# A change to a kernel

A Trainium2 kernel in Tile. Each change is traced through the code before it is run; then its result is given, and at the end why.

## The inputs

From the reference program:

~~~python
D_MODEL = 1024
BATCH = 1
SEQ = 256
DEPTH = 2
MEM_LEN = 256
D_FF = 2816
LN_EPS = 1e-5
RMS_EPS = 1e-6
ROPE_THETA = 10000.0
DEEPNORM_ALPHA = (2 * DEPTH) ** 0.25
DEEPNORM_BETA = (8 * DEPTH) ** -0.25
Q_BLOCK = 128
NEG_INF = -1e30
N_BRANCHES = 4
GMLP_CHUNK = 128
GMLP_GROUPS = 4
GMLP_WIDTH = 512
GMLP_GROUP_DIM = GMLP_WIDTH // GMLP_GROUPS
CONV_WIDTH = 512
CONV_K = 3
MLA_HEADS = 8
MLA_Q_RANK = 256
MLA_KV_RANK = 128
MLA_NOPE = 64
MLA_ROPE = 32
MLA_V = 64
NSA_HEADS = 8
NSA_KV_GROUPS = 2
NSA_HPG = NSA_HEADS // NSA_KV_GROUPS
NSA_DIM = 64
NSA_KV_WIDTH = NSA_KV_GROUPS * NSA_DIM
CMP_BLOCK = 32
CMP_STRIDE = 16
SLC_BLOCK = 64
SLC_TOPK = 8
WINDOW = 512
XATTN_HEADS = 4
XATTN_DIM = 128
IN_SPLITS = (GMLP_WIDTH, GMLP_WIDTH,
             CONV_WIDTH, CONV_WIDTH, CONV_WIDTH,
             MLA_Q_RANK, MLA_KV_RANK, MLA_ROPE,
             NSA_HEADS * NSA_DIM) + (NSA_KV_WIDTH,) * 6 + (NSA_HEADS * 3,) + (D_MODEL,) * N_BRANCHES
IN_WIDTH = sum(IN_SPLITS)
~~~

The reference program's inputs, by name, type and shape:

~~~text
x: float32 [1, 256, 1024]
mem: float32 [1, 256, 1024]
ffn1_w1: float32 [2, 1024, 2816]
ffn1_w3: float32 [2, 1024, 2816]
ffn1_w2: float32 [2, 2816, 1024]
ln1_g: float32 [2, 1024]
ln1_b: float32 [2, 1024]
w_in: float32 [2, 1024, 8376]
b_in: float32 [2, 8376]
gmlp_ln_g: float32 [2, 512]
gmlp_ln_b: float32 [2, 512]
gmlp_ws: float32 [2, 4, 128, 128]
gmlp_bs: float32 [2, 4, 128]
gmlp_wout: float32 [2, 512, 1024]
conv_w: float32 [2, 3, 512]
conv_wout: float32 [2, 512, 1024]
mla_qnorm_g: float32 [2, 256]
mla_kvnorm_g: float32 [2, 128]
mla_wuq: float32 [2, 256, 768]
mla_wukv: float32 [2, 128, 1024]
mla_wout: float32 [2, 512, 1024]
nsa_pe_k: float32 [2, 32, 64]
nsa_pe_v: float32 [2, 32, 64]
nsa_wcmp_k: float32 [2, 32, 64, 64]
nsa_wcmp_v: float32 [2, 32, 64, 64]
nsa_wout: float32 [2, 512, 1024]
w_o: float32 [2, 1024, 1024]
ln2_g: float32 [2, 1024]
ln2_b: float32 [2, 1024]
xattn_wq: float32 [2, 1024, 512]
xattn_wk: float32 [2, 1024, 512]
xattn_wv: float32 [2, 1024, 512]
xattn_wo: float32 [2, 512, 1024]
ln3_g: float32 [2, 1024]
ln3_b: float32 [2, 1024]
ffn2_w1: float32 [2, 1024, 2816]
ffn2_w3: float32 [2, 1024, 2816]
ffn2_w2: float32 [2, 2816, 1024]
ln4_g: float32 [2, 1024]
ln4_b: float32 [2, 1024]
~~~

## The kernel

This version passes the check below. Parts that the changes do not touch are left out, as marked.

~~~python
import math
from contextlib import ExitStack
import numpy as np
import concourse.bass as bass
import concourse.tile as tile
from concourse import mybir
F32 = mybir.dt.float32
F32R = mybir.dt.float32r
I32 = mybir.dt.int32
AF = mybir.ActivationFunctionType
ALU = mybir.AluOpType
AX = mybir.AxisListType
PSUM = bass.MemoryType.PSUM
P = 128
D = 1024
SEQ = 256
MEM = 256
DEPTH = 2
FF = 2816
LN_EPS = 1e-5
RMS_EPS = 1e-6
ALPHA = (2 * DEPTH) ** 0.25
NEG = -1e30
NT = SEQ // P
KD = D // P
HEADS = 8
NCMP = 15
SPLITS = [("u", 512), ("v", 512), ("cb", 512), ("cc", 512), ("ch", 512), ("qlat", 256), ("kvlat", 128),
          ("krope", 32), ("nq", 512), ("nkc", 128), ("nvc", 128), ("nks", 128), ("nvs", 128), ("nkw", 128),
          ("nvw", 128), ("ngate", 24), ("ga", 1024), ("gb", 1024), ("gc", 1024), ("gd", 1024)]
OFF = {}
_o = 0
for _n, _w in SPLITS:
    OFF[_n] = (_o, _o + _w)
    _o += _w
IN_WIDTH = _o
def _in_columns():
    r = lambda n: np.arange(*OFF[n])
    nq = r("nq").reshape(2, 4, 64).transpose(1, 0, 2).reshape(-1)
    gate = r("ngate").reshape(2, 4, 3)
    gate = np.concatenate([gate[:, :, 0].T.reshape(-1), gate[:, :, 1].reshape(-1), gate[:, :, 2].reshape(-1)])
    groups = [("za", [nq]), ("zb", [r("nks"), r("nkw"), r("nkc"), r("nvc")]),
              ("zc", [r("qlat"), r("kvlat"), r("krope")]), ("zd", [r("nvs"), r("nvw"), gate]),
              ("v", [r("v")]), ("u", [r("u")]), ("cc", [r("cc")]), ("ch", [r("ch")]), ("cb", [r("cb")]),
              ("ga", [r("ga")]), ("gb", [r("gb")]), ("gc", [r("gc")]), ("gd", [r("gd")])]
    cols, where, o = [], {}, 0
    for n, parts in groups:
        c = np.concatenate(parts)
        where[n] = (o, len(c))
        cols.append(c)
        o += len(c)
    return np.concatenate(cols), where
IN_COLS, ZW = _in_columns()
TURNED = ("u", "cc", "ch", "cb")
BCOLS = np.concatenate([np.arange(ZW[n][0], ZW[n][0] + 512) for n in TURNED])
WOUT_ROWS = np.arange(512).reshape(2, 4, 64).transpose(1, 0, 2).reshape(-1)
def _rope(pos, dim):
    inv = np.float32(10000.0) ** (-(np.arange(0, dim, 2, dtype=np.float32) / np.float32(dim)))
    ang = pos.astype(np.float32)[:, None] * inv[None, :].astype(np.float32)
    c, s = np.cos(ang), np.sin(ang)
    return np.concatenate([c, c], -1), np.concatenate([-s, s], -1)
def _constants():
    parts, where, o = [], {}, 0
    def put(name, a):
        nonlocal o
        a = np.asarray(a, np.float32)
        full = np.zeros((P, int(np.prod(a.shape[1:]))), np.float32)
        full[: a.shape[0]] = a.reshape(a.shape[0], -1)
        where[name] = (o, full.shape[1])
        parts.append(full)
        o += full.shape[1]
    i = np.arange(P)
    put("ident", np.eye(P))
    put("mhalf", np.full((P, 1), -0.5))
    put("cmask", np.where(i[None, :] <= i[:, None], 0.0, NEG))
    put("tri", i[:, None] <= i[None, :])
    pos = np.arange(SEQ)
    for nm, dim in (("rm", 32), ("rn", 64)):
        c, s = _rope(pos, dim)
        put(nm + "c", c.reshape(NT, P, dim).transpose(1, 0, 2))
        put(nm + "s", s.reshape(NT, P, dim).transpose(1, 0, 2))
    end = np.arange(NCMP) * 16 + 31
    valid = (end[None, :] <= pos[:, None]).reshape(NT, P, NCMP).transpose(1, 0, 2)
    put("cmpmask", np.where(valid, 0.0, NEG))
    put("cmpvalid", valid)
    sel = np.zeros((94, 4, 2, NCMP))
    for g in range(2):
        for n in range(NCMP):
            sel[64 + g * NCMP + n, :, g, n] = 1.0
    put("sel", sel)
    blk = np.zeros((4, 2, NCMP, 4, 2))
    for j in range(4):
        for g in range(2):
            blk[j, g, :, j, g] = 1.0
    put("blk", blk.reshape(120, 8))
    bd = np.zeros((2, 64, 2, NCMP))
    bd[0, :, 0] = 1.0
    bd[1, :, 1] = 1.0
    put("bd", bd.reshape(P, 30))
    c, s = _rope(np.tile(end, 2), 64)
    put("rcc", c)
    put("rcs", s)
    return np.concatenate(parts, 1), where
CONSTS, CW = _constants()
WEIGHTS = ["ffn1_w1", "ffn1_w3", "ffn1_w2", "w_in", "gmlp_wout", "conv_wout", "mla_wuq", "mla_wukv", "mla_wout",
           "nsa_wout", "w_o", "xattn_wq", "xattn_wk", "xattn_wv", "xattn_wo", "ffn2_w1", "ffn2_w3", "ffn2_w2"]
WSHAPE = {"ffn1_w1": (D, FF), "ffn1_w3": (D, FF), "ffn1_w2": (FF, D), "w_in": (D, IN_WIDTH),
          "gmlp_wout": (512, D), "conv_wout": (512, D), "mla_wuq": (256, 768), "mla_wukv": (128, 1024),
          "mla_wout": (512, D), "nsa_wout": (512, D), "w_o": (D, D), "xattn_wq": (D, 512), "xattn_wk": (D, 512),
          "xattn_wv": (D, 512), "xattn_wo": (512, D), "ffn2_w1": (D, FF), "ffn2_w3": (D, FF), "ffn2_w2": (FF, D)}
WTOTAL = DEPTH * sum(a * b for a, b in WSHAPE.values())
ROWS = {"ln1_g": D, "ln1_b": D, "ln2_g": D, "ln2_b": D, "ln3_g": D, "ln3_b": D, "ln4_g": D, "ln4_b": D,
        "b_in": IN_WIDTH, "gmlp_ln_g": 512, "gmlp_ln_b": 512, "gmlp_bs": 512, "mla_qnorm_g": 256, "mla_kvnorm_g": 128}
ROW_OFF = {}
# ... lines 115 to 118 left out
ROW_TOTAL = _o
SMALL = {"ws": 512, "bcol": 16, "cw": 12, "pek": 16, "pev": 16, "wck": 1024, "wcv": 1024}
SM_OFF = {}
# ... lines 122 to 125 left out
SM_TOTAL = _o
BRANCHES = (("a", "gmlp_wout"), ("b", "conv_wout"), ("d", "nsa_wout"), ("c", "mla_wout"))
RAW_BUFS = 4
RING_BUFS = 8
SA_BUFS = 24
SF_BUFS = 17
ORDERS = ["lunNcM12".replace("Nc", "cN"), "nlucNM12", "nclu1NM2", "nlc1uNM2", "lnuc1N2M", "nlc1NuM2", "l1uncNM2", "lnc1uMN2"]
ORDER = 5
POOLB = "bd"
MPRI = 600
X1PRI = 800
WPRI = 400
DEFER = 3
WARM = 10
class Build:
    def __init__(self, ctx, tc, aps):
# ... lines 142 to 144 left out
        pool = lambda n, **k: ctx.enter_context(tc.tile_pool(name=n, bufs=1, **k))
        self.p = pool("p")
        self.ps = pool("ps", space=PSUM)
# ... lines 148 to 150 left out
        self.cst = self.p.tile([P, CONSTS.shape[1] - P], F32, name="cst")
        self.ident = self.p.tile([P, P], F32, name="ident")
        self.xh = self.p.tile([P, NT, KD, P], F32R, name="xh")
        self.xl = self.p.tile([P, NT, KD, P], F32R, name="xl")
    def nm(self, s):
        self.uid += 1
        return f"{s}_{self.uid}"
    def c(self, name, rows=P):
        o, w = CW[name]
        o -= P
        return self.cst[:rows, o:o + w]
    def s(self, name, cols=512, dt=F32):
        t = self.p.tile([P, 512], dt, name=self.nm(name), tag="s" + self.stream,
                        bufs=SA_BUFS if self.stream == "a" else SF_BUFS)
        return t[:, :cols] if cols != 512 else t
    def tiny(self, name, cols=1, dt=F32):
        t = self.p.tile([P, 16], dt, name=self.nm(name), tag="tiny" + self.stream, bufs=24 if self.stream == "a" else 16)
        return t[:, :cols]
    def par(self, name, cols):
        return self.p.tile([P, cols], F32, name=self.nm(name), tag="par_" + name, bufs=1)
    def acc(self):
        return self.ps.tile([P, 512], F32, name=self.nm("acc"), tag="acc", bufs=3)
    def oacc(self):
        return self.ps.tile([P, 512], F32, name=self.nm("oacc"), tag="oacc", bufs=1)
    def tr(self):
        if self.stream == "f":
            return self.acc()
        return self.ps.tile([P, 512], F32, name=self.nm("tr"), tag="tr", bufs=2)
    def att(self):
        return self.ps.tile([P, 512], F32, name=self.nm("att"), tag="att", bufs=2)
    def row(self, name, l, o, w, dst):
        base = l * ROW_TOTAL + ROW_OFF[name] + o
        self.nc.sync.dma_start(dst, self.a["rows"][0:1, base:base + w].to_broadcast([P, w]))
    def small(self, name, l, dst, c0=0, w=None):
        w = w or SMALL[name]
        o = l * SM_TOTAL + SM_OFF[name] + c0
        self.nc.sync.dma_start(dst, self.a["small"][:, o:o + w])
    def unit(self, W, l, k0, nk, c0, w):
        nc = self.nc
        self.plan.append((W, l, k0, nk, c0, w))
        n = nk * w
        with self.tc.high_priority(offset=WPRI):
            src = self.a["wflat"][self.woff:self.woff + P * n].rearrange("(p f) -> p f", p=P)
            self.woff += P * n
            kp = max(1, 1024 // w)
            steps = [(k, min(kp, nk - k)) for k in range(0, nk, kp)]
            if self.woff == P * n:
                steps = [(0, 1), (1, 1)] + steps[1:]
            pieces = {}
            for k, kn in steps:
                m = kn * w
                raw = self.p.tile([P, 1024], F32, name=self.nm("raw"), tag="raw", bufs=RAW_BUFS)
                nc.sync.dma_start(raw[:, :m], src[:, k * w:k * w + m])
                hi = self.p.tile([P, 1024], F32R, name=self.nm("wh"), tag="wh", bufs=RING_BUFS)
                lo = self.p.tile([P, 1024], F32R, name=self.nm("wl"), tag="wl", bufs=RING_BUFS)
                nc.scalar.copy(hi[:, :m], raw[:, :m])
                nc.vector.tensor_sub(lo[:, :m], raw[:, :m], hi[:, :m])
                for i in range(kn):
                    pieces[k + i] = hi, lo, i
        def get(k, n0, n1):
            hi, lo, r = pieces[k]
            return hi[:, r * w + n0:r * w + n1], lo[:, r * w + n0:r * w + n1]
        return nk, get
    def mm3(self, out, ah, al, bh, bl, start, stop):
        mm = self.nc.tensor.matmul
        mm(out, ah, bh, start=start, stop=False, skip_group_check=True)
        mm(out, ah, bl, start=False, stop=False, skip_group_check=True)
        mm(out, al, bh, start=False, stop=stop, skip_group_check=True)
    def cols(self, W, l, c0, w, kt):
        nk = min(kt, max(1, 2048 // w))
        if w == 416 or w == 280:
            nk = 4
        ks = list(range(0, kt, nk))
        return [self.unit(W, l, k, e - k, c0, w) for k, e in zip(ks, ks[1:] + [kt])]
    def group(self, out, src, units, n0, n1):
        kt = sum(u[0] for u in units)
        i = 0
        for nk, get in units:
            for k in range(nk):
                ah, al = src(i)
                bh, bl = get(k, n0, n1)
                self.mm3(out, ah, al, bh, bl, i == 0, i == kt - 1)
                i += 1
                if i == DEFER:
                    self.flush()
    def flush(self, all=False):
        while self.later:
            self.later.pop(0)()
            if not all:
                break
    def split(self, ps, hi, lo, scale=1.0):
        nc = self.nc
        if scale == 1.0:
            nc.scalar.copy(hi, ps)
            nc.vector.tensor_sub(lo, ps, hi)
        else:
            nc.scalar.activation(hi, ps, AF.Copy, scale=scale)
            nc.vector.scalar_tensor_tensor(lo, ps, scale, hi, op0=ALU.mult, op1=ALU.subtract)
    def pair(self, name, src):
        h, lo = self.s(name + "h", dt=F32R), self.s(name + "l", dt=F32R)
        self.split(src, h, lo)
        return h, lo
    def transposes(self, srcs, rows=P, part=P):
        t = self.tr()
        for i, s in enumerate(srcs):
            self.nc.tensor.transpose(t[:rows, i * part:(i + 1) * part], s, self.ident[:part, :part])
        return t
    def big(self, t):
        return self.xh[:, t], self.xl[:, t]
    def both(self, k):
        return self.xh[:, :, k, :], self.xl[:, :, k, :]
    def to_xT(self, t, x, scale=1.0):
        h, lo = self.big(t)
        for q in range(2):
            ps = self.transposes([x[:, (4 * q + i) * P:(4 * q + i + 1) * P] for i in range(4)])
            pv = ps.rearrange("p (k t) -> p k t", k=4)
            self.split(pv, h[:, 4 * q:4 * q + 4, :], lo[:, 4 * q:4 * q + 4, :], scale)
        return lambda k: (h[:, k, :], lo[:, k, :])
    def rstd(self, var, scale, eps):
        nc = self.nc
        y, v = self.tiny("rstd"), self.tiny("var")
        nc.vector.tensor_scalar(v, var, scale, eps, op0=ALU.mult, op1=ALU.add)
        nc.gpsimd.tensor_tensor(y, v, self.c("mhalf"), op=ALU.pow)
        return y
    def stats(self, x, n):
        nc = self.nc
        h = n // 512
        st = self.p.tile([P, 2, 6], F32, name=self.nm("st"), tag="st", bufs=4)
        for i in range(h):
            nc.vector.bn_stats(st[:, i, :], x[:, i * 512:(i + 1) * 512])
        mv = self.tiny("mv", 2)
        nc.vector.bn_aggr(mv, st[:, :h, :])
        return mv
    def ln_params(self, which, l):
        nc = self.nc
        g = self.p.tile([P, D], F32, name=self.nm("lng"), tag="lng", bufs=1)
        b = self.p.tile([P, D], F32, name=self.nm("lnb"), tag="lnb", bufs=1)
        self.row(f"ln{which}_g", l, 0, D, g)
        self.row(f"ln{which}_b", l, 0, D, b)
        return g, b
    def layer_norm(self, t, accs, g, b, last=False):
        with self.tc.high_priority():
            return self._layer_norm(t, accs, g, b, last)
    def _layer_norm(self, t, accs, g, b, last):
        nc = self.nc
        x = self.x[t]
        st = self.p.tile([P, 2, 6], F32, name=self.nm("st"), tag="st", bufs=4)
# ... lines 298 to 360 left out
                def back(h=h, hh=hh, hl=hl, w=w):
                    ps = self.transposes([h[:, i * P:(i + 1) * P] for i in range(w // P)])
                    self.split(ps[:, :w], hh, hl)
                self.later.append(back)
        g, b = self.ln_params(lnw, l)
        def src(t, k):
            return tuple(z[:, (k % 4) * P:(k % 4 + 1) * P] for z in hT[t, k // 4])
        out = self.wide(w2, l, FF // P, src, (1,) * 8 + (3,))
        self.xT = [self.layer_norm(t, out[t], g, b, last) for t in range(NT)]
    def z(self, l, names, evac):
# ... lines 371 to 377 left out
        for t in range(NT):
            for n, w, u, bias in us:
                a = self.acc()
                self.group(a[:, :w], self.xT[t], u, 0, w)
                evac(n, t, a[:, :w], bias)
    def turned(self, W, l, c0, evac, src, units=None):
        us = units or self.cols(W, l, c0, 512, KD)
        for b in range(2):
            a = self.acc()
            for f in range(2):
                i = 0
                for nk, get in us:
                    for k in range(nk):
                        o = (2 * b + f) * P
                        self.mm3(a[:, f * SEQ:(f + 1) * SEQ], *get(k, o, o + P), *src(i), i == 0, i == KD - 1)
                        i += 1
                        if i == DEFER:
                            self.flush()
            evac(b, a)
    def rope(self, out, x, cos, sin, heads, half, rows=P):
        nc = self.nc
        n = heads * 2 * half
        t1, t2 = self.s("r1", n)[:rows], self.s("r2", n)[:rows]
        v1 = t1.rearrange("p (h d) -> p h d", h=heads)
        v2 = t2.rearrange("p (h d) -> p h d", h=heads)
        bc = lambda a: a[:, None, :].to_broadcast([rows, heads, a.shape[1]])
        nc.vector.tensor_mul(v1, x, bc(cos))
        nc.vector.tensor_mul(v2[:, :, :half], x[:, :, half:], bc(sin[:, :half]))
        nc.vector.tensor_mul(v2[:, :, half:], x[:, :, :half], bc(sin[:, half:]))
        nc.vector.tensor_add(out, v1, v2)
    def softmax(self, ps, heads, keys, scale, mask_at, gate=None):
        nc = self.nc
        n = heads * keys
        v = ps[:, :n].rearrange("p (h k) -> p h k", h=heads)
        if mask_at is not None:
            m = self.c("cmask")[:, None, :].to_broadcast([P, heads, P])
            nc.vector.tensor_add(v[:, :, mask_at:mask_at + P], v[:, :, mask_at:mask_at + P], m)
        mx = self.tiny("mx", heads)
        nc.vector.reduce_max(mx, v, axis=AX.X)
        nm = self.tiny("nm", heads)
        nc.vector.tensor_scalar(nm, mx, -scale, None, op0=ALU.mult)
        e = self.s("e", n)
        sm = self.tiny("sm", heads)
        for h in range(heads):
            nc.scalar.activation(e[:, h * keys:(h + 1) * keys], ps[:, h * keys:(h + 1) * keys], AF.Exp,
                                 bias=nm[:, h:h + 1], scale=scale, accum_out=sm[:, h:h + 1])
        r = self.tiny("r", heads)
        nc.vector.reciprocal(r, sm)
        if gate is not None:
            r2 = self.tiny("rg", heads)
            nc.vector.tensor_mul(r2, r, gate)
            r = r2
        ev = e.rearrange("p (h k) -> p h k", h=heads)
        nc.vector.tensor_mul(ev, ev, r[:, :, None].to_broadcast([P, heads, keys]))
        return e
    def attention(self, t, qT, kT, vT, scale, start, last, place, side, gate=None):
        nc = self.nc
        nk = (t + 1) * P
        per = 512 // nk
        banks = [0, 4] if t == 0 else [0, 4, 2, 6]
        for b in range(0, len(banks), 2):
            pair = banks[b:b + 2]
            pss = [self.att() for _ in pair]
            for i in range(per):
                for s in range(t + 1):
                    for h0, ps in zip(pair, pss):
                        nc.tensor.matmul(ps[:, i * nk + s * P:i * nk + (s + 1) * P], qT(h0 + i), kT(h0 + i, s),
                                         start=True, stop=True, skip_group_check=True)
            pTs = []
            for h0, ps in zip(pair, pss):
                e = self.softmax(ps, per, nk, scale, t * P, None if gate is None else gate[:, h0:h0 + per])
                pt = self.transposes([e[:, i * P:(i + 1) * P] for i in range(4)])
                pTs.append(self.s("pT"))
                nc.scalar.copy(pTs[-1], pt)
            jobs = [(h0 + i, s, pT[:, (i * (t + 1) + s) * P:(i * (t + 1) + s + 1) * P])
                    for h0, pT in zip(pair, pTs) for s in range(t + 1) for i in range(per)]
            sides = [[j for j in jobs if side(j[0]) == x] for x in range(2)]
            for h, s, p in (j for two in zip(*sides) for j in two):
                nc.tensor.matmul(place(h), vT(h, s), p, start=s == 0 and start(h), stop=last and s == t,
                                 skip_group_check=True)
    def nsa_prepare(self, S):
        nc = self.nc
        qT, kT, gate = {}, {}, {}
        for t in range(NT):
            q = S["za", t]
            qv = q.rearrange("p (h d) -> p h d", h=8)
            self.rope(qv, qv, self.c("rnc").rearrange("p (t d) -> p t d", t=NT)[:, t],
                      self.c("rns").rearrange("p (t d) -> p t d", t=NT)[:, t], 8, 32)
            k = S["zb", t]
            kv = k[:, :256].rearrange("p (h d) -> p h d", h=4)
            self.rope(kv, kv, self.c("rnc").rearrange("p (t d) -> p t d", t=NT)[:, t],
                      self.c("rns").rearrange("p (t d) -> p t d", t=NT)[:, t], 4, 32)
            ps = self.transposes([q[:, j * P:(j + 1) * P] for j in range(4)])
            qT[t] = self.s("qT")
            nc.scalar.copy(qT[t], ps)
            ps = self.transposes([k[:, j * P:(j + 1) * P] for j in range(2)])
            kT[t] = self.s("kT", 256)
            nc.scalar.copy(kT[t], ps[:, :256])
            gt = self.p.tile([P, 24], F32, name=self.nm("gate"), tag="gate", bufs=2)
            nc.scalar.activation(gt, S["zd", t][:, 256:280], AF.Tanh, scale=0.5)
            nc.vector.tensor_scalar(gt, gt, 0.5, 0.5, op0=ALU.mult, op1=ALU.add)
            gate[t] = gt
        return qT, kT, gate
    def nsa_attention(self, S, qT, kT, gate, kc, vrep):
        nc = self.nc
        scale = 64 ** -0.5
        o = {}
        for t in range(NT):
            ob = self.oacc()
            qv = qT[t].rearrange("p (j t) -> p j t", j=4)
            obv = ob.rearrange("p (j t) -> p j t", j=4)
            hq = lambda h: qv[(h // 4) * 64:(h // 4) * 64 + 64, h % 4, :]
            place = lambda h: obv[(h // 4) * 64:(h // 4) * 64 + 64, h % 4, :]
            for br in range(2):
                hk = lambda h, s: kT[s][(h // 4) * 64:(h // 4) * 64 + 64, br * P:(br + 1) * P]
                hv = lambda h, s: S["zd", s][:, br * P + (h // 4) * 64:br * P + (h // 4) * 64 + 64]
                self.attention(t, hq, hk, hv, scale, lambda h: br == 0 and h % 4 == 0, False, place,
                               lambda h: h // 4, gate[t][:, 8 + 8 * br:16 + 8 * br])
            ps = self.att()
            for j in range(4):
                nc.tensor.matmul(ps[:, j * 30:(j + 1) * 30], qv[:, j, :], kc, start=True, stop=True,
                                 skip_group_check=True)
            v = ps[:, :120].rearrange("p (h n) -> p h n", h=8)
            cm = self.c("cmpmask").rearrange("p (t n) -> p t n", t=NT)[:, t][:, None, :].to_broadcast([P, 8, NCMP])
            cv = self.c("cmpvalid").rearrange("p (t n) -> p t n", t=NT)[:, t][:, None, :].to_broadcast([P, 8, NCMP])
            e = self.s("ec", 120)
            ev = e.rearrange("p (h n) -> p h n", h=8)
            nc.vector.tensor_add(ev, v, cm)
            mx = self.tiny("mx", 8)
            nc.vector.reduce_max(mx, ev, axis=AX.X)
            nc.vector.tensor_sub(ev, ev, mx[:, :, None].to_broadcast([P, 8, NCMP]))
            nc.scalar.activation(e, e, AF.Exp, scale=scale)
            sm = self.tiny("sm", 8)
# ... lines 511 to 525 left out
    def compress(self, S):
        nc = self.nc
        parts = []
        for i, (nmw, nmp) in enumerate((("wck", "pek"), ("wcv", "pev"))):
            pe = S[nmp]
            kc = self.s("kc2")
            kv = kc.rearrange("p (g t) -> p g t", g=2)
            ps = self.tr()
            pv = ps.rearrange("p (g t) -> p g t", g=2)
            for t in range(NT):
                for g in range(2):
                    src = S["zb", t][:, 256 + i * P + g * 64:256 + i * P + (g + 1) * 64]
                    for par in range(2):
                        nc.tensor.matmul(pv[par * 64:(par + 1) * 64, g, t * P:(t + 1) * P], src, self.ident,
                                         start=True, stop=True, skip_group_check=True)
            nc.scalar.copy(kv[:64], pv[:64])
            nc.scalar.copy(kv[64:, :, :SEQ - 1], pv[64:, :, 1:])
            kcp = self.s("kcp", 480)
            kpv = kcp.rearrange("p (l g n) -> p l g n", l=16, g=2)
            for g in range(2):
                b = kv[:, g, :]
                src = bass.AP(tensor=b.tensor, offset=b.offset, ap=[b.ap[0], [2, 16], [16, NCMP]])
                nc.vector.tensor_add(kpv[:, :, g, :], src, pe[:, :, None].to_broadcast([P, 16, NCMP]))
            parts.append((kcp, S[nmw]))
        po = self.att()
        for k in range(16):
            for i, (kcp, w) in enumerate(parts):
                nc.tensor.matmul(po[64 * i:64 * i + 30, :64], kcp[:, k * 30:(k + 1) * 30],
                                 w[k // 8][:, k % 8 * 64:(k % 8 + 1) * 64], start=k == 0, stop=k == 15,
                                 skip_group_check=True)
        c = self.s("cmp", P)
        kr = self.s("kraw", 64)[:30]
        nc.scalar.copy(kr, po[:30, :64])
        nc.scalar.copy(c[64:94, :64], po[64:94, :64])
        cv = c[:30].rearrange("p (u d) -> p u d", u=2)
        self.rope(cv[:, 0:1, :], kr[:, None, :], self.c("rcc", 30), self.c("rcs", 30), 1, 32, rows=30)
        nc.vector.tensor_copy(cv[:, 1, :], cv[:, 0, :])
        pt = self.tr()
        nc.tensor.transpose(pt[:, :30], c[:30], self.ident[:30, :30])
        kcT = self.s("kcT", 30)
        nc.vector.tensor_mul(kcT, pt[:, :30], self.c("bd"))
        pr = self.tr()
        nc.tensor.matmul(pr[:120, :64], self.c("sel", 94)[64:], c[64:94, :64], start=True, stop=True,
                         skip_group_check=True)
        vr = self.s("vrep")[:120]
        nc.vector.tensor_mul(vr.rearrange("p (h d) -> p h d", h=8),
                             pr[:120, None, :64].to_broadcast([120, 8, 64]),
                             self.c("blk", 120)[:, :, None].to_broadcast([120, 8, 64]))
        return kcT, vr
    def mla_latents(self, S):
        nc = self.nc
        qg = S["qg"]
        latT = {}
        kpe = {}
        for t in range(NT):
            z = S["zc", t]
            sq = self.s("sq", 384)
            ss = self.tiny("ss", 2)
            for i, (a, b) in enumerate(((0, 256), (256, 384))):
                nc.scalar.activation(sq[:, a:b], z[:, a:b], AF.Square, accum_out=ss[:, i:i + 1])
                r = self.rstd(ss[:, i:i + 1], 1.0 / (b - a), RMS_EPS)
                nc.vector.scalar_tensor_tensor(z[:, a:b], z[:, a:b], r, qg[:, a:b], op0=ALU.mult, op1=ALU.mult)
            ps = self.transposes([z[:, i * P:(i + 1) * P] for i in range(3)])
            h, lo = self.s("lh", 384, F32R), self.s("ll", 384, F32R)
            self.split(ps[:, :384], h, lo)
            latT[t] = (h, lo)
            kp = self.s("kpe", 32)
            self.rope(kp[:, None, :], z[:, None, 384:416], self.c("rmc").rearrange("p (t d) -> p t d", t=NT)[:, t],
                      self.c("rms").rearrange("p (t d) -> p t d", t=NT)[:, t], 1, 16)
            kpe[t] = kp
        return latT, kpe
    def mla_up(self, l, latT, kpe):
        nc = self.nc
        uq = self.unit("mla_wuq", l, 0, 2, 0, 768)
        ukv = self.unit("mla_wukv", l, 0, 1, 0, 1024)
        qT, kT, V = {}, {}, {}
        for t in range(NT):
            h, lo = latT[t]
            cos = self.c("rmc").rearrange("p (t d) -> p t d", t=NT)[:, t]
            sin = self.c("rms").rearrange("p (t d) -> p t d", t=NT)[:, t]
            V[t] = self.s("mv")
            for half in range(2):
                a = self.att()
                self.group(a[:, :384], lambda k: (h[:, k * P:(k + 1) * P], lo[:, k * P:(k + 1) * P]), [uq],
                           half * 384, half * 384 + 384)
                q = self.s("mq", 384)
                nc.scalar.copy(q, a[:, :384])
                qv = q.rearrange("p (h d) -> p h d", h=4)
                self.rope(qv[:, :, 64:], qv[:, :, 64:], cos, sin, 4, 16)
                ps = self.transposes([qv[:, i, :] for i in range(4)], rows=96)
                qT[t, half] = self.s("mqT")[:96]
                nc.scalar.copy(qT[t, half], ps[:96])
                a = self.att()
                self.group(a, lambda k: (h[:, 256:], lo[:, 256:]), [ukv], half * 512, half * 512 + 512)
                av = a.rearrange("p (h d) -> p h d", h=4)
                k = self.s("mk", 384)
                kv = k.rearrange("p (h d) -> p h d", h=4)
                nc.scalar.copy(kv[:, :, :64], av[:, :, :64])
                nc.vector.tensor_copy(V[t].rearrange("p (h d) -> p h d", h=8)[:, half * 4:half * 4 + 4, :],
                                      av[:, :, 64:])
                nc.vector.tensor_copy(kv[:, :, 64:], kpe[t][:, None, :].to_broadcast([P, 4, 32]))
                ps = self.transposes([kv[:, i, :] for i in range(4)], rows=96)
                kT[t, half] = self.s("mkT")[:96]
                nc.scalar.copy(kT[t, half], ps[:96])
        return qT, kT, V
    def mla_attention(self, qT, kT, V):
        nc = self.nc
        o = {}
        for t in range(NT):
            ob = self.oacc()
            obv = ob.rearrange("p (j t) -> p j t", j=4)
            sl = lambda h: slice((h % 4) * P, (h % 4 + 1) * P)
            self.attention(t, lambda h: qT[t, h // 4][:, sl(h)], lambda h, s: kT[s, h // 4][:, sl(h)],
                           lambda h, s: V[s][:, h * 64:(h + 1) * 64], 96 ** -0.5, lambda h: h < 2, True,
                           lambda h: obv[(h % 2) * 64:(h % 2) * 64 + 64, h // 2, :], lambda h: h % 2)
            o[t] = self.pair("oC", ob)
        return o
    def gmlp(self, l, S):
        nc = self.nc
        g, b, ws, bs = S["gg"], S["gb"], S["ws"], S["bs"]
        wv = ws.rearrange("p (g t) -> p g t", g=4)
        nc.vector.tensor_mul(wv, wv, self.c("tri")[:, None, :].to_broadcast([P, 4, P]))
        out = {}
        for t in range(NT):
            v = S["v", t]
            mv = self.stats(v, 512)
            r = self.rstd(mv[:, 1:2], 1.0, LN_EPS)
            nc.vector.scalar_tensor_tensor(v, v, mv[:, 0:1], g, op0=ALU.subtract, op1=ALU.mult)
            nc.vector.scalar_tensor_tensor(v, v, r, b, op0=ALU.mult, op1=ALU.add)
        sp = {}
        def spatial(j):
            ps = self.acc()
            for i in range(2):
                f = 2 * j + i
                for t in range(NT):
                    nc.tensor.matmul(ps[:, (i * NT + t) * P:(i * NT + t + 1) * P], S["v", t][:, f * P:(f + 1) * P],
                                     ws[:, f * P:(f + 1) * P], start=True, stop=True, skip_group_check=True)
            sp[j] = self.s("sp")
            r = bs[:, j * 2 * P:(j + 1) * 2 * P].rearrange("p (i q) -> p i q", i=2)
            nc.vector.tensor_add(sp[j].rearrange("p (i t q) -> p i t q", i=2, t=NT),
                                 ps.rearrange("p (i t q) -> p i t q", i=2, t=NT),
                                 r[:, :, None, :].to_broadcast([P, 2, NT, P]))
        def gated(j, a):
            for i in range(2):
                sl = slice(i * SEQ, (i + 1) * SEQ)
                nc.vector.scalar_tensor_tensor(sp[j][:, sl], a[:, sl], self.bias("u", 2 * j + i), sp[j][:, sl],
                                               op0=ALU.add, op1=ALU.mult)
            out[j] = self.pair("ya", sp[j])
        for j in range(2):
            spatial(j)
        self.turned("w_in", l, ZW["u"][0], gated, self.both)
        return out
    def bias(self, name, f):
        c = TURNED.index(name) * 4 + f
        return self.bcol[:, c:c + 1]
    def conv(self, l, S):
# ... lines 682 to 684 left out
        z = self.p.tile([P, 4, SEQ + 2], F32, name=self.nm("zpT"), tag="zpT", bufs=1)
        nc.vector.memset(z[:, :, 0:2], 0.0)
        def first(j, a):
            cc[j] = self.s("cc")
            for i in range(2):
                sl = slice(i * SEQ, (i + 1) * SEQ)
                nc.scalar.activation(cc[j][:, sl], a[:, sl], AF.Identity, bias=self.bias("cc", 2 * j + i))
        def second(j, a):
            y[j] = self.s("y")
            for i in range(2):
                f = 2 * j + i
                sl = slice(i * SEQ, (i + 1) * SEQ)
                nc.vector.scalar_tensor_tensor(z[:, f, 2:], a[:, sl], self.bias("ch", f), cc[j][:, sl],
                                               op0=ALU.add, op1=ALU.mult)
                nc.vector.tensor_scalar(y[j][:, sl], z[:, f, 0:SEQ], cwv[:, f, 0:1], None, op0=ALU.mult)
                for k in (1, 2):
                    nc.vector.scalar_tensor_tensor(y[j][:, sl], z[:, f, k:k + SEQ], cwv[:, f, k:k + 1], y[j][:, sl],
                                                   op0=ALU.mult, op1=ALU.add)
        def third(j, a):
            for i in range(2):
                sl = slice(i * SEQ, (i + 1) * SEQ)
                nc.vector.scalar_tensor_tensor(y[j][:, sl], a[:, sl], self.bias("cb", 2 * j + i), y[j][:, sl],
                                               op0=ALU.add, op1=ALU.mult)
            out[j] = self.pair("yb", y[j])
# ... lines 709 to 711 left out
    def mixing(self, l):
        nc = self.nc
        S = {}
        def keep(n, t, a, bias):
            S[n[0], t] = s = self.s("z" + n[0], a.shape[1])
            nc.vector.tensor_add(s, a, bias)
# ... lines 718 to 739 left out
        Y = {}
        R = {}
# ... lines 742 to 756 left out
        M = {}
        for br, W in BRANCHES:
            for halves in ((0,), (1,)) if br != BRANCHES[-1][0] else ((0, 1),):
                T = {}
                def gate(name, t, a, bias):
                    T[t, name[1]] = s = self.s("T")
                    nc.vector.tensor_add(s, a, bias)
                    nc.scalar.activation(s, s, AF.Tanh, scale=0.5)
# ... lines 765 to 768 left out
                        def src(k):
                            o = (k % 2 * NT + t) * P
                            return tuple(y[:, o:o + P] for y in Y[br][k // 2])
                    else:
                        def src(k):
                            return tuple(y[:, k * P:(k + 1) * P] for y in Y[br][t])
# ... lines 775 to 785 left out
        MT = []
# ... lines 787 to 798 left out
        return out, g, b
    def wide(self, W, l, kt, src, blocks):
        out = {t: [self.acc(), self.oacc() if t == 0 else self.acc()] for t in range(NT)}
        k = 0
# ... lines 803 to 819 left out
    def load_memT(self):
        nc = self.nc
        self.memT = []
        self.stream = "f"
        for q in range(KD // 2):
            r = self.s("memr")
            nc.sync.dma_start(r, self.a["memt"][:, q * 512:(q + 1) * 512])
            h, lo = self.s("memh", dt=F32R), self.s("meml", dt=F32R)
            self.split(r, h, lo)
            self.memT += [(h[:, i * MEM:(i + 1) * MEM], lo[:, i * MEM:(i + 1) * MEM]) for i in range(2)]
        self.stream = "a"
        self.KT = {}
    def xattn_k(self, l, pair):
        nc = self.nc
        nk, get = self.unit("xattn_wk", l, 0, KD, pair * 256, 256)
        a = self.att()
        for hh in range(2):
            for k in range(nk):
                self.mm3(a[:, hh * MEM:(hh + 1) * MEM], *get(k, hh * P, (hh + 1) * P), *self.memT[k], k == 0,
                         k == KD - 1)
        self.KT[pair] = self.s("KT")
        nc.scalar.copy(self.KT[pair], a)
    def xattn_v(self, l, s):
        nc = self.nc
        if s == 0:
            self.vu = self.cols("xattn_wv", l, 0, 512, KD)
            self.V = {}
        a = self.acc()
        self.group(a, lambda k: tuple(m[:, s * P:(s + 1) * P] for m in self.memT[k]), self.vu, 0, 512)
        self.V[s] = self.s("XV")
        nc.scalar.copy(self.V[s], a)
    def xattn(self, l):
        nc = self.nc
        scale = 128 ** -0.5
        qT = {}
        self.xattn_v(l, 0)
        def keep(b, a):
            qT[b] = self.s("xqT")
            nc.scalar.copy(qT[b], a)
        self.turned("xattn_wq", l, 0, keep, self.both)
        E = {}
        for t in range(NT):
            for pair in range(2):
                ps = self.att()
                for i in range(2):
                    h = pair * 2 + i
                    nc.tensor.matmul(ps[:, i * MEM:(i + 1) * MEM], qT[pair][:, i * SEQ + t * P:i * SEQ + (t + 1) * P],
                                     self.KT[pair][:, i * MEM:(i + 1) * MEM], start=True, stop=True,
                                     skip_group_check=True)
                E[t, pair] = self.softmax(ps, 2, MEM, scale, None)
        self.xattn_v(l, 1)
        out = {}
        for t in range(NT):
            ob = self.acc()
            for pair in range(2):
                e = E[t, pair]
                pt = self.transposes([e[:, i * P:(i + 1) * P] for i in range(4)])
                pT = self.s("xpT")
                nc.scalar.copy(pT, pt)
                for i in range(2):
                    h = pair * 2 + i
                    for s in range(2):
                        nc.tensor.matmul(ob[:, h * P:(h + 1) * P], self.V[s][:, h * P:(h + 1) * P],
                                         pT[:, (i * 2 + s) * P:(i * 2 + s + 1) * P], start=s == 0, stop=s == 1,
                                         skip_group_check=True)
            oT = self.pair("xo", ob)
            if t == 0:
                us = [self.unit("xattn_wo", l, k, 2, 0, D) for k in (0, 2)]
            out[t] = [self.acc(), self.oacc() if t == 0 else self.acc()]
            for n in range(2):
                for k in range(4):
                    self.mm3(out[t][n], oT[0][:, k * P:(k + 1) * P], oT[1][:, k * P:(k + 1) * P],
                             *us[k // 2][1](k % 2, n * 512, n * 512 + 512), k == 0, k == 3)
        return out
    def run(self):
        nc = self.nc
        self.x = [self.p.tile([P, D], F32, name=f"x{t}") for t in range(NT)]
        self.xT = []
        warm = self.p.tile([P, P], F32, name="warm")
        nc.vector.memset(warm, 0.0)
        a = self.acc()
        for i in range(WARM):
            nc.tensor.matmul(a[:, :P], warm, warm, start=True, stop=True, skip_group_check=True)
        for q in range(2):
            for t in range(NT):
                h, lo = self.big(t)
                r = self.s("xr")
                nc.sync.dma_start(r, self.a["xt"][:, t * D + q * 512:t * D + (q + 1) * 512])
                sl = slice(4 * q, 4 * q + 4)
                self.split(r.rearrange("p (k t) -> p k t", k=4), h[:, sl, :], lo[:, sl, :])
        self.xT = [lambda k, t=t: (self.xh[:, t, k, :], self.xl[:, t, k, :]) for t in range(NT)]
        nc.sync.dma_start(self.ident, self.a["consts"][:, :P])
        for t in range(NT):
            nc.sync.dma_start(self.x[t], self.a["x"][t * P:(t + 1) * P, :])
        nc.sync.dma_start(self.cst, self.a["consts"][:, P:])
        for l in range(DEPTH):
            self.ffn(l, 1, 1)
            out, g, b = self.mixing(l)
            self.xattn_k(l, 1)
            self.xT = [self.layer_norm(t, out[t], g, b) for t in range(NT)]
            g, b = self.ln_params(3, l)
            out = self.xattn(l)
            self.xT = [self.layer_norm(t, out[t], g, b) for t in range(NT)]
            self.ffn(l, 2, 4, last=l == DEPTH - 1)
        assert self.woff == WTOTAL, (self.woff, WTOTAL)
def _layout(inputs, plan):
    f = lambda n: np.asarray(inputs[n], np.float32)
    W = {n: f(n) for n in WEIGHTS}
    W["w_in"] = W["w_in"][:, :, IN_COLS]
    W["nsa_wout"] = W["nsa_wout"][:, WOUT_ROWS, :]
    def cut(n, l, k0, nk, c0, w):
        if isinstance(n, tuple):
            return np.concatenate([cut(m, l, k0, nk, c0, w // len(n)) for m in n], 1)
        return W[n][l, k0 * P:(k0 + nk) * P, c0:c0 + w]
    flat = np.concatenate([
        cut(n, l, k0, nk, c0, w).reshape(nk, P, w).transpose(1, 0, 2).reshape(-1) for n, l, k0, nk, c0, w in plan])
    rows, small = [], []
    b_in = f("b_in")[:, IN_COLS]
    for l in range(DEPTH):
        for n in ROWS:
            rows.append(b_in[l] if n == "b_in" else f(n)[l].reshape(-1))
        small += [
            f("gmlp_ws")[l].transpose(2, 0, 1).reshape(P, 512),
            b_in[l][BCOLS].reshape(16, P).T,
            f("conv_w")[l].reshape(3, 4, P).transpose(2, 1, 0).reshape(P, 12),
            f("nsa_pe_k")[l].reshape(16, 2, 64).transpose(1, 2, 0).reshape(P, 16),
            f("nsa_pe_v")[l].reshape(16, 2, 64).transpose(1, 2, 0).reshape(P, 16),
            f("nsa_wcmp_k")[l].reshape(16, 2, 64, 64).transpose(1, 2, 0, 3).reshape(P, 1024),
            f("nsa_wcmp_v")[l].reshape(16, 2, 64, 64).transpose(1, 2, 0, 3).reshape(P, 1024),
        ]
    return {"wflat": flat, "rows": np.concatenate(rows)[None, :], "small": np.concatenate(small, 1),
            "consts": CONSTS, "x": f("x")[0],
            "xt": f("x")[0].reshape(NT, P, KD, P).transpose(3, 0, 2, 1).reshape(P, -1),
            "memt": f("mem")[0].reshape(MEM, KD, P).transpose(2, 1, 0).reshape(P, -1)}
_SHAPES = {"wflat": (WTOTAL,), "rows": (1, DEPTH * ROW_TOTAL), "small": (P, DEPTH * SM_TOTAL),
           "consts": CONSTS.shape, "x": (SEQ, D), "xt": (P, NT * D), "memt": (P, KD * MEM)}
def _program():
    import concourse.bacc as bacc
    nc = bacc.Bacc("TRN2", target_bir_lowering=False, num_devices=1)
    aps = {n: nc.dram_tensor(f"in_{n}_dram", s, F32, kind="ExternalInput").ap() for n, s in _SHAPES.items()}
    aps["out"] = nc.dram_tensor("out_0_dram", (SEQ, D), F32, kind="ExternalOutput").ap()
    with tile.TileContext(nc) as tc:
        with ExitStack() as ctx:
            b = Build(ctx, tc, aps)
            b.run()
    return nc, b.plan
def kernel(**inputs):
    from concourse.bass_utils import run_bass_kernel_spmd
    nc, plan = _program()
    arrays = {f"in_{n}_dram": np.ascontiguousarray(a) for n, a in _layout(inputs, plan).items()}
    r = run_bass_kernel_spmd(nc, [arrays], core_ids=[0])
    return r.results[0]["out_0_dram"].reshape(1, SEQ, D)
~~~

## The check

Each version is built for the chip and then run in the instruction-level simulator with its race detector on. The run must end, and the outputs must be finite and agree with the reference within bounds. A version can fail by a data race, a semaphore race, a deadlock, NaN or inf, wrong values, a read of memory that it has not written, or a refusal by the build. The simulator fills memory that was never written with NaN and refuses most reads of bytes that still belong to an earlier tile. Tile gives a tile its slot at its first write; tiles of one tag take their slots in the order in which the code first writes them, while other ready work may be reordered; a deadlock over slots is found when the kernel is built. The race detector takes semaphore waits and drains, with what follows from them, as order. Queue order serves between TensorE's matmuls and transposes, except in the row-tile case below; on another engine it does not order a compute instruction's write after an earlier compute instruction's read, whatever the distance. It also counts as data races, when nothing orders them, two engines on one PSUM bank and 32-partition quadrant, reads included; two matmuls from different row tiles of one tiling mode into one bank and quadrant; and two Pool instructions in which different Q7 cores both read or both write the same 16 partitions, the cores being counted from each operand's start partition. A wait on an engine's compute instruction covers its earlier compute instructions. Most reads of SBUF or PSUM bytes last written under another tensor's name are refused, padding included.

## Change 1, to the kernel above

~~~diff
--- before.py
+++ after.py
@@ -54,6 +54,11 @@
 TURNED = ("u", "cc", "ch", "cb")
 BCOLS = np.concatenate([np.arange(ZW[n][0], ZW[n][0] + 512) for n in TURNED])
 WOUT_ROWS = np.arange(512).reshape(2, 4, 64).transpose(1, 0, 2).reshape(-1)
+_byhalf = np.arange(8).reshape(2, 4).T.reshape(-1)
+_h = np.arange(768).reshape(8, 96)[_byhalf]
+UQ_COLS = np.concatenate([_h[:, :64].reshape(-1), _h[:, 64:].reshape(-1)])
+_h = np.arange(1024).reshape(8, 128)
+UKV_COLS = np.concatenate([_h[_byhalf, :64].reshape(-1), _h[:, 64:].reshape(-1)])
 def _rope(pos, dim):
     inv = np.float32(10000.0) ** (-(np.arange(0, dim, 2, dtype=np.float32) / np.float32(dim)))
     ang = pos.astype(np.float32)[:, None] * inv[None, :].astype(np.float32)
@@ -440,9 +445,13 @@
             pss = [self.att() for _ in pair]
             for i in range(per):
                 for s in range(t + 1):
-                    for h0, ps in zip(pair, pss):
-                        nc.tensor.matmul(ps[:, i * nk + s * P:i * nk + (s + 1) * P], qT(h0 + i), kT(h0 + i, s),
-                                         start=True, stop=True, skip_group_check=True)
+                    o = slice(i * nk + s * P, i * nk + (s + 1) * P)
+                    two = isinstance(qT(0), tuple)
+                    for j in range(1 + two):
+                        for h0, ps in zip(pair, pss):
+                            a, b = qT(h0 + i), kT(h0 + i, s)
+                            nc.tensor.matmul(ps[:, o], a[j] if two else a, b[j] if two else b, start=j == 0,
+                                             stop=j == two, skip_group_check=True)
             pTs = []
             for h0, ps in zip(pair, pss):
                 e = self.softmax(ps, per, nk, scale, t * P, None if gate is None else gate[:, h0:h0 + per])
@@ -586,56 +595,76 @@
                 r = self.rstd(ss[:, i:i + 1], 1.0 / (b - a), RMS_EPS)
                 nc.vector.scalar_tensor_tensor(z[:, a:b], z[:, a:b], r, qg[:, a:b], op0=ALU.mult, op1=ALU.mult)
             ps = self.transposes([z[:, i * P:(i + 1) * P] for i in range(3)])
-            h, lo = self.s("lh", 384, F32R), self.s("ll", 384, F32R)
-            self.split(ps[:, :384], h, lo)
-            latT[t] = (h, lo)
-            kp = self.s("kpe", 32)
-            self.rope(kp[:, None, :], z[:, None, 384:416], self.c("rmc").rearrange("p (t d) -> p t d", t=NT)[:, t],
+            if t == 0:
+                lat = [(self.s("qh", dt=F32R), self.s("ql", dt=F32R)), (self.s("kh", 256, F32R), self.s("kl", 256, F32R))]
+                lat = [tuple(y.rearrange("p (k q) -> p k q", q=SEQ) for y in x) for x in lat]
+            pv = ps[:, :384].rearrange("p (k t) -> p k t", k=3)
+            for (h, lo), sl in zip(lat, (slice(0, 2), slice(2, 3))):
+                self.split(pv[:, sl, :], h[:, :, t * P:(t + 1) * P], lo[:, :, t * P:(t + 1) * P])
+            kp = self.s("kpe", P)
+            nc.gpsimd.memset(kp, 0.0)
+            kv = kp.rearrange("p (i d) -> p i d", i=2)
+            self.rope(kv[:, 0:1, :32], z[:, None, 384:416], self.c("rmc").rearrange("p (t d) -> p t d", t=NT)[:, t],
                       self.c("rms").rearrange("p (t d) -> p t d", t=NT)[:, t], 1, 16)
+            nc.vector.tensor_copy(kv[:, 1, :32], kv[:, 0, :32])
             kpe[t] = kp
-        return latT, kpe
-    def mla_up(self, l, latT, kpe):
-        nc = self.nc
-        uq = self.unit("mla_wuq", l, 0, 2, 0, 768)
-        ukv = self.unit("mla_wukv", l, 0, 1, 0, 1024)
-        qT, kT, V = {}, {}, {}
-        for t in range(NT):
-            h, lo = latT[t]
-            cos = self.c("rmc").rearrange("p (t d) -> p t d", t=NT)[:, t]
-            sin = self.c("rms").rearrange("p (t d) -> p t d", t=NT)[:, t]
+        return lat, kpe
+    def mla_up(self, l, lat, kpe):
+        nc = self.nc
+        uq = self.unit("mla_wuq", l, 0, 2, 0, 768)[1]
+        ukv = self.unit("mla_wukv", l, 0, 1, 0, 1024)[1]
+        q, k = lat
+        qn, kn, qp, V = {}, {}, {}, {}
+        kt = self.s("kpT", SEQ)
+        for t in range(NT):
+            ps = self.transposes([kpe[t]])
+            nc.scalar.copy(kt[:, t * P:(t + 1) * P], ps[:, :P])
+        def rotary(t):
+            tok = slice(t * P, (t + 1) * P)
+            a = self.att()
+            for i in range(2):
+                self.mm3(a[:, :256], q[0][:, i, tok], q[1][:, i, tok], *uq(i, 512, 768), i == 0, i == 1)
+            y = self.s("qp")
+            nc.gpsimd.memset(y, 0.0)
+            self.rope(y.rearrange("p (h d) -> p h d", h=8)[:, :, :32], a[:, :256].rearrange("p (h d) -> p h d", h=8),
+                      self.c("rmc").rearrange("p (t d) -> p t d", t=NT)[:, t],
+                      self.c("rms").rearrange("p (t d) -> p t d", t=NT)[:, t], 8, 16)
+            return y
+        def nope(out, w, x, nk):
+            for b in range(2):
+                a = self.att()
+                for f in range(2):
+                    for i in range(nk):
+                        o = (2 * b + f) * P
+                        self.mm3(a[:, f * SEQ:(f + 1) * SEQ], *w(i, o, o + P), x[0][:, i, :], x[1][:, i, :], i == 0,
+                                 i == nk - 1)
+                out[b] = self.s("nope")
+                nc.scalar.copy(out[b], a)
+        ys = [rotary(t) for t in range(NT)]
+        nope(kn, ukv, k, 1)
+        nope(qn, uq, q, 2)
+        for t in range(NT):
+            tok = slice(t * P, (t + 1) * P)
+            ps = self.transposes([ys[t][:, g * P:(g + 1) * P] for g in range(4)])
+            qp[t] = self.s("qpT")
+            nc.scalar.copy(qp[t], ps)
+            a = self.att()
+            self.mm3(a, k[0][:, 0, tok], k[1][:, 0, tok], *ukv(0, 512, 1024), True, True)
             V[t] = self.s("mv")
-            for half in range(2):
-                a = self.att()
-                self.group(a[:, :384], lambda k: (h[:, k * P:(k + 1) * P], lo[:, k * P:(k + 1) * P]), [uq],
-                           half * 384, half * 384 + 384)
-                q = self.s("mq", 384)
-                nc.scalar.copy(q, a[:, :384])
-                qv = q.rearrange("p (h d) -> p h d", h=4)
-                self.rope(qv[:, :, 64:], qv[:, :, 64:], cos, sin, 4, 16)
-                ps = self.transposes([qv[:, i, :] for i in range(4)], rows=96)
-                qT[t, half] = self.s("mqT")[:96]
-                nc.scalar.copy(qT[t, half], ps[:96])
-                a = self.att()
-                self.group(a, lambda k: (h[:, 256:], lo[:, 256:]), [ukv], half * 512, half * 512 + 512)
-                av = a.rearrange("p (h d) -> p h d", h=4)
-                k = self.s("mk", 384)
-                kv = k.rearrange("p (h d) -> p h d", h=4)
-                nc.scalar.copy(kv[:, :, :64], av[:, :, :64])
-                nc.vector.tensor_copy(V[t].rearrange("p (h d) -> p h d", h=8)[:, half * 4:half * 4 + 4, :],
-                                      av[:, :, 64:])
-                nc.vector.tensor_copy(kv[:, :, 64:], kpe[t][:, None, :].to_broadcast([P, 4, 32]))
-                ps = self.transposes([kv[:, i, :] for i in range(4)], rows=96)
-                kT[t, half] = self.s("mkT")[:96]
-                nc.scalar.copy(kT[t, half], ps[:96])
-        return qT, kT, V
+            nc.scalar.copy(V[t], a)
+        return (qn, qp), (kn, kt), V
     def mla_attention(self, qT, kT, V):
         nc = self.nc
         o = {}
         for t in range(NT):
             ob = self.oacc()
             obv = ob.rearrange("p (j t) -> p j t", j=4)
-            sl = lambda h: slice((h % 4) * P, (h % 4 + 1) * P)
-            self.attention(t, lambda h: qT[t, h // 4][:, sl(h)], lambda h, s: kT[s, h // 4][:, sl(h)],
+            (qn, qp), (kn, kt) = qT, kT
+            rows = lambda h: slice(h // 4 * 64, h // 4 * 64 + 64)
+            half = lambda x, h, i: x[h % 4 // 2][rows(h), h % 2 * SEQ + i * P:h % 2 * SEQ + i * P + P]
+            part = lambda x, h, c: x[rows(h), c * P:(c + 1) * P]
+            self.attention(t, lambda h: (half(qn, h, t), part(qp[t], h, h % 4)),
+                           lambda h, s: (half(kn, h, s), part(kt, h, s)),
                            lambda h, s: V[s][:, h * 64:(h + 1) * 64], 96 ** -0.5, lambda h: h < 2, True,
                            lambda h: obv[(h % 2) * 64:(h % 2) * 64 + 64, h // 2, :], lambda h: h % 2)
             o[t] = self.pair("oC", ob)
@@ -927,6 +956,7 @@
     W = {n: f(n) for n in WEIGHTS}
     W["w_in"] = W["w_in"][:, :, IN_COLS]
     W["nsa_wout"] = W["nsa_wout"][:, WOUT_ROWS, :]
+    W["mla_wuq"], W["mla_wukv"] = W["mla_wuq"][:, :, UQ_COLS], W["mla_wukv"][:, :, UKV_COLS]
     def cut(n, l, k0, nk, c0, w):
         if isinstance(n, tuple):
             return np.concatenate([cut(m, l, k0, nk, c0, w // len(n)) for m in n], 1)
~~~

### Trace

1. The hunks.
- `UQ_COLS`, `UKV_COLS`: host column orders, heads taken as 0,4,1,5,2,6,3,7.
- `attention`: with tuple operands, two accumulating matmuls per score block into the `att` tiles.
- `mla_latents`: `qh`, `ql`, `kh`, `kl` (F32R, tag `s`) shared over both t; `kpe` widened to 128 columns, with a GpSimd memset.
- `mla_up`: new `kpT`, `qp`, `nope`, `qpT` (tag `s`); `mv` as before; PSUM tags `att` (2) and `tr` (2), weights from `wh`/`wl` (8 each).
- `mla_attention`: new `rows`, `half`, `part`.
- `_layout`: applies the column orders.
- The lines of `mixing` that call these functions, and their order, are left out.

2. Column layout. `_byhalf` = [[0,1,2,3],[4,5,6,7]].T flattened = 0,4,1,5,2,6,3,7. In `wuq`, columns 0..511 are nope parts: block g of 128 holds head g, then head g+4. Columns 512..767 hold the rope parts, 32 each, in that order. In `wukv`, 0..511 are k-nope likewise, and 512..1023 are V in natural order, since `_h[:, 64:]` is not permuted. `V[s][:, h * 64:(h + 1) * 64]` matches that.

3. `unit` for 768 wide: kp = max(1, 1024//768) = 1, two pieces. `uq(i, 512, 768)` lies inside the written `hi[:, :768]`. `ukv` is one piece of 1024. Three of 8 ring slots are held, as many as before.

4. `mla_latents`. `qh` viewed with q=256 is [P,2,256], `kh` is [P,1,256]. `pv[:, 0:2, :]` is [P,2,128] into `h[:, :, t*128:(t+1)*128]`; shapes agree. t=0 writes columns 0..127 and t=1 writes 128..255 of every k, so `x[0][:, i, :]` in `nope` reads 256 written columns. `split` has ScalarE and VectorE reading one `tr` bank, but `tensor_sub(lo, ps, hi)` reads `hi`, so it waits on the copy. The second pair's copy against the first pair's subtraction is a two-engine pair on one PSUM tile, which Tile serialises.

5. `kpe`. The memset targets SBUF, legal on GpSimd, and writes all 128 columns. The rope writes 0..31 and the copy writes 64..95, both ordered after the memset as writes to the same tile. Source 0..31 and destination 64..95 of the copy do not overlap. After the transpose, `kt` rows 0..31 and 64..95 hold the rope key, and rows 32..63 and 96..127 are zero. Memsets of `kp` and `y` are separate tiles with the same partition-to-core mapping, so no two Q7 cores meet on one group of 16 partitions.

6. `rotary`. `a[:, :256]` is written by six matmuls, the first with start. `rope` reads it as [P,8,32]; n = 8·2·16 = 256, each `tensor_mul` has one PSUM input. The output is `y` as [P,8,64], first 32 of each slot. Slot 2g is head g, slot 2g+1 is head g+4. Transposing `ys[t][:, g*128:(g+1)*128]` puts head g on rows 0..31 and head g+4 on rows 64..95. `part(qp[t], h, h % 4)` for h=5 gives rows 64..127, block 1: head 5. The padding rows give zero times zero.

7. `nope`. For b=1, f=0: o=256, block 2, heads 2 and 6, written to columns 0..255. `half(x, 6, i)`: tile 6%4//2 = 1, rows 64..127, column 0·256 + i·128. It agrees. For h=3: tile 1, rows 0..63, column 256 + i·128, where f=1, o=384 is block 3. The f=1 start clears the bank's bits only after f=0 has finished accumulating, and the data stay. The scale 96^-0.5 is unchanged.

8. Can one start clear an open group? The Trainium skill, "PSUM — Partial Sum Buffer", says a first matmul clears the written-bits of its whole bank on the quadrants it writes. Order for one (i,s): j=0 into `pss[0]`, j=0 into `pss[1]`, j=1 into `pss[0]`, j=1 into `pss[1]`. The two tiles are live together and so lie in different banks. Between j=0 and j=1 of a bank stands only the other bank's matmul. The next (i,s) starts after the group has closed. Each block is nope plus rope. `stop=j == two` gives 0==True false, 1==True true. For NSA, `two` is False: one trip, start and stop both set.

9. Row tiles in one bank? The operands now have 64 rows, starting at partition 0 or 64. The same skill page warns that different row tiles may not write one bank at once.
- t=0: per=4, pair [0,4]. `pss[0]` takes heads 0..3, all rows 0..63; `pss[1]` takes heads 4..7, rows 64..127.
- t=1: per=2, pair [0,4] takes heads 0,1 and 4,5; pair [2,6] takes 2,3 and 6,7. The first tile is always row tile 0, the second row tile 64.
Both operands of each matmul use `rows(h)`, so they start on the same partition. Within one use, a bank sees one row tile.

10. Across slot reuse: an `att` slot may pass from row tile 0 to row tile 64. The new tile's first matmul waits for the release of the old, which depends on the softmax's ScalarE and VectorE reads, and those waited by semaphore on the old matmuls. The pair is ordered. The full-row matmuls of `mla_up` are likewise separated by their evacuating copies.

11. `att` slots in `mla_up`: eight tiles in turn (2 rotary, 4 nope, 2 V). Each is read out by `rope` or a copy that needs only `s` slots, and none is held across another. Each `tr` tile is copied out before two more are written.

12. Tag `s` slots, 24 in stream a. Held between `mla_latents` and `mla_up`: before, `lh`, `ll`, `kpe` for two t, 6; now 4 + 2 = 6. Held into attention: before, 4 `mqT` + 4 `mkT` + 2 `mv` = 10; now `kt` 1 + 4 `nope` + 2 `qpT` + 2 `mv` = 9. Peak in `mla_up` now, at the write of `qn[0]`: 4 latents, `kt`, 2 `ys`, 3 `nope` = 10. `qh`/`ql` then free, and the count stays near 10. Before, at t=1, half 0: 5 results, 3 latents, `mv`, `mq`, 2 rope temporaries = 12. The peak in `mla_up` does not grow. `kp` is first written by the memset, before the rope's `r1`, `r2`, one slot earlier than before; how many other tiles are live there depends on the omitted lines. No new tag is added, and no tag's allocated tile size or `bufs` changes (`s` always allocates [P, 512]), so SBUF and PSUM totals are unchanged.

13. Weighing. Indices, coverage and accumulation flags agree with the new layout, and slot demand does not rise at the peak of `mla_up`. The riskiest new access is the 64-row score matmul pair: `banks = [0, 4] if t == 0 else [0, 4, 2, 6]` with `rows` keyed on `h // 4` keeps one row tile per bank, and the j loop closes each group before the next start. The remaining doubt is a slot deadlock in the omitted order. The version should pass.

Verdict before the run: it passes the check (chance of passing: 82 in 100).

### Result

The version passed the check.

## Why change 1 passed

A near version failed with a data race:

~~~text
PsumBankConflict: PSUM bank conflict (core 0): PE WRITE(att_629_2717) and the earlier PE WRITE(att_629_2717) both use PSUM bank 7, partitions 0-31, and nothing orders them: the earlier instruction is PE instruction #1769 and engine PE is only synchronized with PE instructions through #1748. PSUM collision: two Tensor Engine matmuls from different row tiles (stationary operands at SBUF partitions 0 and 64, tiling mode 64x128) write the same PSUM bank quadrant (partitions 0-127 and 0-127) without ordering. The PE array runs different row tiles of one tiling mode concurrently; on trn2 this is NRT error 1004 (PSUM_COLLISION) at 4 or more fp32 columns per matmul and silently wrong sums at 1-2 col [cut]
~~~

From that version to this one (the hunks that bear on the fault; 3 others are left out):

~~~diff
--- before.py
+++ after.py
@@ -55,8 +55,9 @@
 BCOLS = np.concatenate([np.arange(ZW[n][0], ZW[n][0] + 512) for n in TURNED])
 WOUT_ROWS = np.arange(512).reshape(2, 4, 64).transpose(1, 0, 2).reshape(-1)
-_h = np.arange(768).reshape(8, 96)
+_byhalf = np.arange(8).reshape(2, 4).T.reshape(-1)
+_h = np.arange(768).reshape(8, 96)[_byhalf]
 UQ_COLS = np.concatenate([_h[:, :64].reshape(-1), _h[:, 64:].reshape(-1)])
 _h = np.arange(1024).reshape(8, 128)
-UKV_COLS = np.concatenate([_h[:, :64].reshape(-1), _h[:, 64:].reshape(-1)])
+UKV_COLS = np.concatenate([_h[_byhalf, :64].reshape(-1), _h[:, 64:].reshape(-1)])
 def _rope(pos, dim):
     inv = np.float32(10000.0) ** (-(np.arange(0, dim, 2, dtype=np.float32) / np.float32(dim)))
@@ -445,11 +446,11 @@
             for i in range(per):
                 for s in range(t + 1):
+                    o = slice(i * nk + s * P, i * nk + (s + 1) * P)
                     two = isinstance(qT(0), tuple)
-                    both = [(ps, h0 + (i ^ (two and h0 == pair[1])), h0) for h0, ps in zip(pair, pss)]
-                    for j in range(2 if two else 1):
-                        for ps, h, h0 in both:
-                            o = (h - h0) * nk + s * P
-                            a, b = (qT(h)[j], kT(h, s)[j]) if two else (qT(h), kT(h, s))
-                            nc.tensor.matmul(ps[:, o:o + P], a, b, start=j == 0, stop=j == two, skip_group_check=True)
+                    for j in range(1 + two):
+                        for h0, ps in zip(pair, pss):
+                            a, b = qT(h0 + i), kT(h0 + i, s)
+                            nc.tensor.matmul(ps[:, o], a[j] if two else a, b[j] if two else b, start=j == 0,
+                                             stop=j == two, skip_group_check=True)
             pTs = []
             for h0, ps in zip(pair, pss):
@@ -654,7 +661,8 @@
             obv = ob.rearrange("p (j t) -> p j t", j=4)
             (qn, qp), (kn, kt) = qT, kT
-            half = lambda x, h, i: x[h // 4][h % 2 * 64:h % 2 * 64 + 64, h % 4 // 2 * SEQ + i * P:h % 4 // 2 * SEQ + i * P + P]
-            part = lambda x, h, c: x[h % 4 * 32:h % 4 * 32 + 32, c * P:(c + 1) * P]
-            self.attention(t, lambda h: (half(qn, h, t), part(qp[t], h, h // 4)),
+            rows = lambda h: slice(h // 4 * 64, h // 4 * 64 + 64)
+            half = lambda x, h, i: x[h % 4 // 2][rows(h), h % 2 * SEQ + i * P:h % 2 * SEQ + i * P + P]
+            part = lambda x, h, c: x[rows(h), c * P:(c + 1) * P]
+            self.attention(t, lambda h: (half(qn, h, t), part(qp[t], h, h % 4)),
                            lambda h, s: (half(kn, h, s), part(kt, h, s)),
                            lambda h, s: V[s][:, h * 64:(h + 1) * 64], 96 ** -0.5, lambda h: h < 2, True,
~~~

The exposed place is the score loop in `attention`, whose MLA operands now have 64 rows, starting at partition 0 or 64. The rule comes from the Trainium skill, "PSUM — Partial Sum Buffer": matmuls from different row tiles may not write one bank at once. The message agrees with the page.

In the near version `half` chose rows by `h % 2 * 64`, while each `att` tile collects consecutive heads (0..3 or 4..7 at t=0). One tile therefore took nope matmuls from partitions 0 and 64 with only queue order between them. The message fits: both writes name `att_629_2717`, stationary operands at 0 and 64, mode 64x128. It names no heads; the pair is likely two neighbouring heads. The swap `i ^ (two and h0 == pair[1])` changed only the order, and each bank still received both row tiles.

Here `rows = lambda h: slice(h // 4 * 64, h // 4 * 64 + 64)` serves both `half` and `part`, and `_byhalf` puts heads g and g+4 in one weight block. The pairs [0, 4] and [2, 6] give the first tile only heads 0..3 and the second only heads 4..7, so each bank sees one row tile. NSA was already protected, since `hq` and `hk` key on `h // 4`. A chip run: not run.

The trace in hindsight. Step 9 decided it: each `att` tile sees one row tile.

One count in step 12 is false: "5 results, 3 latents, `mv`, `mq`, 2 rope temporaries = 12". `V[1]` is first written by the `tensor_copy` after that rope, so it holds no slot yet, and the count is 11. The old peak comes at t=1, half 1: 3 `mqT`, 3 `mkT`, 2 `mv`, 3 latents, `mq` and 2 temporaries, 14. The conclusion that the peak in `mla_up` does not grow stands.

Step 12's total for tag `s` rested on left-out lines of `mixing`. The result settles that doubt: the build found no slot deadlock.

To carry over. When a change gives matmuls operands of fewer than 128 rows at different start partitions, list for each PSUM tile the start partition of every matmul that writes it. Reordering the matmuls does not help if one bank and quadrant still receives two row tiles of one tiling mode without a wait or an explicit drain between them.
